# A change to a kernel

A Trainium2 kernel in raw Bass. Each change is traced through the code before it is run; then its result is given, and at the end why.

## The inputs

From the reference program:

~~~python
D_MODEL = 1024
BATCH = 1
SEQ = 256
DEPTH = 2
D_FF = 2816
NORM_EPS = 1e-6
LRU_WIDTH = 512
LRU_HEADS = 8
LRU_HEAD_DIM = LRU_WIDTH // LRU_HEADS
LRU_CONV_WIDTH = 4
LRU_C = 8.0
MLA_HEADS = 8
QK_NOPE_DIM = 64
QK_ROPE_DIM = 32
V_HEAD_DIM = 64
Q_LORA_RANK = 384
KV_LORA_RANK = 256
ROPE_THETA = 10000.0
Q_BLOCK = 128
CONV_CH = 512
CONV_WIDTH = 31
N_BRANCH = 3
IN_A = 2 * LRU_WIDTH
IN_B = Q_LORA_RANK + KV_LORA_RANK + QK_ROPE_DIM
IN_C = 2 * CONV_CH
IN_G = N_BRANCH * D_MODEL
D_IN = IN_A + IN_B + IN_C + IN_G
MAX_POS_OFFSET = 4096
N_HEADS = 16
HEAD_DIM = 64
ATTN_WIDTH = N_HEADS * HEAD_DIM
DILATED_PATTERNS = ((128, 1), (512, 4), (2048, 16))
N_GROUPS = len(DILATED_PATTERNS)
FOX_Q_BLOCK = 128
ROT_DIM = HEAD_DIM // 4
ROPE_THETA_2 = 500000.0
D_FF_2 = -(-8 * D_MODEL // (3 * 256)) * 256
RMS_EPS = 1e-6
NEG_INF = -1e30
N_MIXERS = 2
N_A_LAYERS = (DEPTH + 1) // 2
N_B_LAYERS = DEPTH // 2
_drawn_inputs = setup_inputs
def setup_inputs(seed=0):
    out = dict(first_inputs(seed))
    for name, value in second_inputs(seed + 1).items():
        if name != "x":
            out[name + "_2"] = value
    return out
def setup_inputs(seed=0):
    import zlib
    import numpy as np
    out = dict(_drawn_inputs(seed))
    spreads = {}
    factors = {'ffn1_norm': 3.658,
     'mix_norm': 2.968,
     'lru_b_gate': 8.0,
     'q_norm': 8.0,
     'kv_norm': 8.0,
     'conv_ln_g': 3.847,
     'conv_ln_b': 3.898,
     'ffn2_norm': 4.258,
     'a_norm_2': 6.989,
     'b_norm_2': 6.551,
     'ffn_norm_2': 2.667,
     'final_norm_2': 2.667}
    for name, (base, spread) in spreads.items():
        noise = np.random.default_rng([zlib.crc32(name.encode()), seed]).standard_normal(out[name].shape)
        drawn = base * np.exp(spread * noise) if base else spread * noise
        out[name] = __import__('jax').numpy.asarray(drawn.astype(out[name].dtype))
    for name, factor in factors.items():
        out[name] = (out[name] * factor).astype(out[name].dtype)
    return out
~~~

## The kernel

This version passes the check below. Parts that the changes do not touch are left out, as marked.

~~~python
from contextlib import ExitStack
import numpy as np
import concourse.bass as bass
from concourse import mybir
F32, F32R, BF16, I32 = mybir.dt.float32, mybir.dt.float32r, mybir.dt.bfloat16, mybir.dt.int32
ACT, ALU = mybir.ActivationFunctionType, mybir.AluOpType
AX = mybir.AxisListType.X
P = 128
S, D, DEPTH = 256, 1024, 2
RB = S // P
KT = D // P
FF = 2816
UNITS = FF // 256
W = 512
# ... lines 15 to 18 left out
HD, NH, GROUPS, ROT = 64, 16, 3, 16
# ... lines 20 to 29 left out
PAIRS = NH // 2
CHUNKS_OF_PAIR = [(t, g) for t in "qkv" for g in range(GROUPS)]
# ... lines 32 to 35 left out
def dil_run(u, kinds):
    at = [n for n, c in enumerate(dil_chunks(u)) if c[1] in kinds]
# ... lines 38 to 54 left out
FOX_TURNS = (NORM_TURNS + [(f"{qk}{n}", "act" if n % 2 == 0 else "dve") for qk in "qk" for n in range(8)]
             + [(f"o{n}", "split") for n in range(4)])
MIX_UNITS = [("glu", 2, "act"), ("val", 2, "act"), ("pa0", 2, "act"), ("pa1", 2, "act"), ("pb0", 2, "dve"), ("pb1", 1, "dve"),
             ("g00", 2, "dve"), ("uq0", 1, "act"), ("uq1", 1, "act"), ("uk", 1, "act"), ("uv", 0, "act"),
             ("g01", 2, "dve"), ("y00", 1, "dve"), ("y01", 1, "dve"),
             ("g10", 2, "dve"), ("g11", 2, "dve"), ("g20", 2, "dve"), ("g21", 2, "dve"),
# ... lines 61 to 67 stand in the diff
        self.names = [n for n, *_ in items]
        self.kind = {n: k for n, *_, k in items}
        self.items = items
    def place(self, name):
        return self.names.index(name)
    def upto(self, name, *kinds):
        return sum(self.kind[n] in kinds for n in self.names[:self.place(name) + 1])
# ... lines 75 to 78 left out
def turn_counts(turns):
    o = Order(turns)
    return {"turn": len(turns), "thi": o.total("split"), "tdve": o.total("split", "dve"), "tact": o.total("act")}
def unit_counts(units):
    o = Order(units)
    return {"unit": len(units), "udve": o.total("dve", "both"), "uact": o.total("act", "both"), "slot": sum(n for _, n, _ in units)}
COUNTS = {
    "ffn": {"slot": 3 * UNITS, **turn_counts(FFN_TURNS), "x": 4, "norm": 1, "ffn": 1, "gain": 1},
    "mix": {**unit_counts(MIX_UNITS), **turn_counts(MIX_TURNS), "x": 4, "norm": 1, "mix": 1, "gain": 1},
    "fin": {"x": 4, "norm": 1},
    "dil": {**unit_counts(DIL_UNITS), **turn_counts(DIL_TURNS), "x": 4, "norm": 1, "head": NH, "gain": 1},
    "fox": {**unit_counts(FOX_UNITS), **turn_counts(FOX_TURNS), "x": 4, "norm": 1, "head": NH, "gain": 1},
}
KEYS = ("slot", "turn", "thi", "tdve", "tact", "x", "norm", "gain", "ffn", "unit", "udve", "uact", "mix", "head")
LAYER = ("ffn", "mix", "ffn")
TAIL = ("dil", "ffn", "fox", "ffn", "fin")
class Base:
    def __init__(self, at, layer, first, final, ffn_scale):
        self.ffn_scale, self.layer = ffn_scale, layer
        self.first, self.final = first, final
        self.next, self.early = None, False
        self.by_residue = self.loads_final_gain = False
        self.slot, self.unit, self.udve, self.uact = at["slot"], at["unit"], at["udve"], at["uact"]
        self.turn, self.thi, self.tdve, self.tact = at["turn"], at["thi"], at["tdve"], at["tact"]
        self.x, self.norm, self.gain, self.ffn, self.mix, self.head = (at[k] for k in ("x", "norm", "gain", "ffn", "mix", "head"))
        self.ring, self.third = at["slot"] % 3, at["slot"] // 3
def bases():
    assert all(COUNTS[p].get("turn", 0) % 2 == 0 for p in COUNTS)
    at, phases = dict.fromkeys(KEYS, 0), []
    for n, p in enumerate(LAYER * DEPTH + TAIL):
        in_layers = n < len(LAYER) * DEPTH
        phases.append((p, Base(at, n // len(LAYER), first=in_layers and n % len(LAYER) == 0,
                               final=n >= len(LAYER) * DEPTH + len(TAIL) - 2, ffn_scale=0.5 if in_layers else 1.0)))
        at = {k: at[k] + COUNTS[p].get(k, 0) for k in KEYS}
    for (before, b), (p, after) in zip(phases, phases[1:]):
        after.by_residue = p == "dil"
# ... lines 115 to 118 left out
NSLOTS = bases()[1]["slot"]
# ... lines 120 to 134 left out
def program(nc, w_stream, gains, vecs, gate_w, chunks, b_f, fins, consts, x_in, positions, out):
    ctx = ExitStack()
    with ctx:
        def sb(name, shape, dt=F32):
            return ctx.enter_context(nc.sbuf_tensor(name, shape, dt))
        def sem(name):
            return ctx.enter_context(nc.semaphore(name))
# ... lines 142 to 158 left out
        psum = ctx.enter_context(nc.psum_tensor("psum", [P, 8, W], F32))
# ... lines 160 to 168 left out
        ss, rs, rs8, ss4, rs4 = sm(2), sm(2), sm(2), sm(4), sm(4)
        mhalf, lsc, lexp, lt = sm(8), sm(4), sm(4), sm(20)
        negmax, den, rden = sm(32), sm(32), sm(32)
        posf, bf_bc = sm(2), sm(NH)
# ... lines 173 to 215 left out
        x_q, x_k = region(0, RB, NH, HD + 2), region(2112, RB, NH, HD + 2)
# ... lines 217 to 221 left out
        x_lf = region(17664, 6, RB * NH)
        rscr = [region(o_junk + 256 * n, RB, MH, 16) for n in range(4)]
        loaded = [sem(f"loaded{r}") for r in range(3)]
        hi_done, lo_done, slot_used = sem("hi_done"), sem("lo_done"), sem("slot_used")
        turned, thi, tdve, tact = sem("turned"), sem("turn_hi"), sem("turn_dve"), sem("turn_act")
        x_done, ss_done, r_done = sem("x_done"), sem("ss_done"), sem("r_done")
        silu_done, h_row, ffn_out = sem("silu_done"), sem("h_row_done"), sem("ffn_out_in_psum")
        udve, uact = sem("unit_out_dve"), sem("unit_out_act")
# ... lines 230 to 261 left out
        bank = lambda b: psum[:, b]
        pair = lambda u: psum[:, 2 * (u % 2):2 * (u % 2) + 2]
        tbank = lambda t: psum[:, 6 + t % 2]
# ... lines 265 to 268 left out
            return (b.ring + i) % 3
        def third(b, i):
            return b.third + (b.ring + i) // 3
        def product_in(eng, b, units, name):
            eng.wait_ge(slot_used, b.slot + units.slots_upto(name))
        def unit_products(eng, b, j):
# ... lines 275 to 285 stand in the diff
            return psum[:, 4 + t // 2, (t % 2) * S:(t % 2 + 1) * S]
        def lru_gate(t):
            return psum[:, 6 + t // 2, (t % 2) * S:(t % 2 + 1) * S]
        def place(groups, bank0, h, rb):
            n = groups * (rb + 1) * P
            if groups == 1:
                return psum[:, bank0 + h % 2, rb * P:rb * P + n]
            if rb == 0:
                return psum[:, {4: 4, 6: 5}[bank0], 0:n]
            first_bank = {4: 2, 6: 6}[bank0]
            return psum[:, first_bank:first_bank + 2].rearrange("p a b -> p (a b)")[:, 0:n]
# ... lines 297 to 302 left out
                ins.then_inc(what, 2)
        def scores(groups, h, rb):
            return place(groups, 4, h, rb)
        def turned_p(groups, h, rb):
            return place(groups, 6, h, rb)
        def buffers(groups):
            return 2 if groups == 1 else 1
# ... lines 310 to 316 stand in the diff
            return ap.rearrange("p (c m) -> p c m", c=4) if b.by_residue else ap
        def dil_tiles(u, group):
            pair_, t, g = dil_chunks(u)[group[0]]
            first = "qk".index(t) * GROUPS + g
            return d_T[pair_ % 3][:, first:first + len(group)], [dil_chunks(u)[n][1] for n in group]
        def dil_bank(i):
# ... lines 323 to 326 left out
        def dil_turned_out(first):
            return psum[:, dil_bank(first), 0:P].rearrange("p (c m) -> p c m", c=2)
# ... lines 329 to 333 left out
        def _(sp):
# ... lines 335 to 347 left out
            sp.dma_start(bf_bc, b_f.partition_broadcast(P)).then_inc(rest_in, 16)
            sp.dma_start(gain_f[:], gains[sum("gain" in COUNTS[p] for p, _ in phases)]).then_inc(rest_in, 16)
            def load(b, i, more=0):
                sp.wait_ge(lo_done, b.slot + more + (i + 1))
                src = w_stream[bass.ds(b.slot + more + (i + 3), 1)].rearrange("a p n -> (a p) n")
                sp.dma_start(raw[:, ring(b, i)], src).then_inc(loaded[ring(b, i)], 16)
            def next_gain(b):
                sp.wait_ge(tdve, b.tdve + 4)
                src = gains[bass.ds(b.gain + 1, 1)].rearrange("a p n -> (a p) n")
                sp.dma_start(gain[:], src).then_inc(gain_in, 16)
            def ffn(b):
                for i in range(8):
                    load(b, i)
                if not b.final:
# ... lines 362 to 367 left out
                if b.loads_final_gain:
                    sp.wait_ge(x_done, b.x + 4)
                    sp.dma_start(gfin, fins[1 if b.final else 0].partition_broadcast(P)).then_inc(fin_in, 16)
# ... lines 371 to 400 left out
        def _(act):
            def split(b, i, more=0, thirds=0):
                r = ring(b, i + 2)
                act.wait_ge(loaded[r], (third(b, i + 2) + thirds - (ring(b, i + 2) == 0)) * 16 + 16)
                if not (i == 0 and isinstance(more, int)):
                    act.wait_ge(slot_used, b.slot + more + i)
# ... lines 407 to 447 left out
            def attention(b, heads, h0, groups, p_rows, p_cols, tail=lambda h: None):
                lag = buffers(groups)
                def turned_out(h):
# ... lines 451 to 453 left out
                    if groups == 1:
                        act.activation(p_cols[h % 2], psum[:, 6 + h % 2, 0:3 * P], ACT.Copy).then_inc(pt_act, 1)
# ... lines 456 to 469 left out
            def unit_wait(b, plan, name):
                product_in(act, b, plan, name)
            def ffn(b):
# ... lines 473 to 483 left out
                def silu(j):
                    unit_products(act, b, j)
                    for rb in range(RB):
                        act.activation(f_sg[:, rb], gate_up(b, j)[:, rb, 0:256], ACT.Silu, scale=rs[:, rb:rb + 1]).then_inc(silu_done, 1)
# ... lines 488 to 492 left out
                def unit(j, ahead=3):
                    split(b, -1, more=j * 3, thirds=j)
                    h_hi(j - 1)
                    split(b, 0, more=j * 3, thirds=j)
                    silu(j)
                    if ahead == 3:
                        split(b, 1, more=j * 3, thirds=j)
# ... lines 500 to 520 left out
            def mix(b):
                plan, units, M = Order(MIX_TURNS), Order(MIX_UNITS), b.mix
                done = [0]
                def upto(i):
                    while done[0] <= i:
                        split(b, done[0])
                        done[0] += 1
# ... lines 528 to 535 left out
                def rows(name, dst, scale):
                    if name == "uk":
                        act.wait_ge(uk_in, M + 1)
                    else:
                        unit_wait(b, units, name)
# ... lines 541 to 575 left out
                def turned_out(p):
                    for h in (2 * p, 2 * p + 1):
# ... lines 578 to 580 left out
                        act.activation(ptm[h % 2], psum[:, 6 + h % 2, 0:3 * P], ACT.Copy).then_inc(mla_pt, 1)
                def o_hi(p):
                    act.wait_ge(mla_pv, M * MPAIRS + p + 1)
                    act.activation(latT[:, 0, p], psum[:, 6, 0:S], ACT.Copy).then_inc(mla_hi, 1)
# ... lines 585 to 701 left out
            def dil(b):
# ... lines 703 to 710 left out
                def rows(u):
                    c0, c1 = (n * P for n in dil_run(u, "qk"))
                    unit_wait(b, units, f"u{u}")
# ... lines 714 to 746 left out
                for k in range(2 * NDIL):
                    u, half = divmod(k, 2)
# ... lines 749 to 780 left out
            def fox(b):
                plan = Order(FOX_TURNS)
                units = Order(FOX_UNITS)
                done = [0]
                def upto(i):
                    while done[0] <= i:
                        split(b, done[0])
                        done[0] += 1
# ... lines 789 to 795 left out
                act.activation(x_lf[:, 1], x_lf[:, 0], ACT.Exp, scale=-1.0).then_inc(fox_act, 1)
                upto(2)
                def heads_out(t, dst, half):
                    for n in range(4 * half, 4 * half + 4, 2):
# ... lines 800 to 802 left out
                for t, row, dst, scale in (("q", x_q, x_qT, rs8), ("k", x_k, x_kT, rs)):
                    for n in range(2):
                        u = units.place(f"{t}{n}")
                        unit_wait(b, units, f"{t}{n}")
                        for rb in range(RB):
                            ins = act.activation(row[:, rb, 8 * n:8 * n + 8, 0:HD], pair(u)[:, rb].rearrange("p (h d) -> p h d", d=HD),
                                                 ACT.Copy, scale=scale[:, rb:rb + 1])
                        ins.then_inc(uact, 1)
                        if t == "q" and n == 0:
                            act.wait_ge(fox_pe, 1)
# ... lines 813 to 821 stand in the diff
                upto(13)
                for n in range(2, 4):
                    hi_turns(b, plan, f"o{n}", xTh[:, 2 * n:2 * n + 2])
                upto(COUNTS["fox"]["slot"] - 2)
                next_norm(b)
                upto(COUNTS["fox"]["slot"] - 1)
            def fin(b):
# ... lines 829 to 835 left out
                def out_left(rb):
                    act.wait_ge(r_done, b.norm + rb + 1)
                    act.wait_ge(xg_done, 4 + 2 * rb + 2)
                    act.activation(x[:, rb, 0:W], d_x[:, rb, 0:W], ACT.Copy, scale=rs[:, rb:rb + 1]).then_inc(out_act, 1)
# ... lines 840 to 851 left out
        def _(dve):
            TS, TT, STT = dve.tensor_scalar, dve.tensor_tensor, dve.scalar_tensor_tensor
            def split(b, i, more=0):
                r = ring(b, i + 2)
                dve.wait_ge(hi_done, b.slot + more + (i + 3))
# ... lines 857 to 865 left out
            def norm_lo(b, half):
                for n in (2 * half, 2 * half + 1):
                    dve.wait_ge(thi, b.thi + (n + 1))
                    for i in range(2):
                        t = 2 * n + i
                        ins = STT(in_order(b, xTl[:, t]), by_token(b, tbank(n)[:, i * S:(i + 1) * S]), gain[:, t:t + 1],
                                  in_order(b, xTh[:, t].bitcast(F32)), ALU.mult, ALU.subtract)
                    ins.then_inc(tdve, 1)
            def lo_turns(b, plan, name, lo, hi, gains_=None, at_=None):
# ... lines 875 to 877 left out
                if gains_ is None:
                    TT(lo, src[:, 0:tiles * S].rearrange("p (t s) -> p t s", s=S), hi.bitcast(F32), ALU.subtract).then_inc(tdve, 1)
                else:
                    for i in range(tiles):
                        ins = STT(lo[:, i], src[:, i * S:(i + 1) * S], gains_[i], hi[:, i].bitcast(F32), ALU.mult, ALU.subtract)
                    ins.then_inc(tdve, 1)
            def copy_turn(b, plan, name, dst, parts):
                dve.wait_ge(turned, b.turn + (plan.place(name) + 1))
                dve.tensor_copy(dst, tbank(plan.place(name))[0:parts].rearrange("p (t s) -> p t s", s=S)).then_inc(tdve, 1)
# ... lines 887 to 904 left out
            def residual(u0, scale, ready, quarters):
                for c, rb in quarters:
                    ready(c, rb)
                    xs = x[:, rb, c * W:(c + 1) * W]
                    STT(xs, pair(u0 + c)[:, rb], scale, xs, ALU.mult, ALU.add).then_inc(x_done, 1)
# ... lines 910 to 951 left out
            def unit_wait(b, plan, name):
                product_in(dve, b, plan, name)
            def ffn(b):
# ... lines 955 to 971 left out
                def h_lo(j):
                    for rb in range(RB):
                        dve.wait_ge(thi, b.thi + j * 2 + (5 + rb))
                        rows = slice(rb * P, (rb + 1) * P)
                        TT(h_of(b, j, 1)[:, :, rows], psum[:, 6 + rb, 0:256].rearrange("p (t s) -> p t s", s=P),
                           h_of(b, j, 0)[:, :, rows].bitcast(F32), ALU.subtract).then_inc(tdve, 1)
                def unit(j, ahead=3):
                    split(b, -1, more=j * 3)
                    h_lo(j - 1)
                    split(b, 0, more=j * 3)
                    h_rows(j)
                    if ahead == 3:
                        split(b, 1, more=j * 3)
# ... lines 985 to 991 left out
                def ready(c, rb):
                    if c == 1 and rb == 1:
                        dve.wait_ge(slot_used, b.slot + 3 * UNITS)
# ... lines 995 to 1019 left out
            def mix(b):
                plan, units, M = Order(MIX_TURNS), Order(MIX_UNITS), b.mix
                done = [0]
                def upto(i):
                    while done[0] <= i:
                        split(b, done[0])
                        done[0] += 1
# ... lines 1027 to 1046 left out
                def biased(name, c, dst):
                    u, n = units.place(name), CHUNKS[c][1]
                    unit_wait(b, units, name)
# ... lines 1050 to 1053 left out
                    ins.then_inc(udve, 1)
# ... lines 1055 to 1061 left out
                def merge(n):
                    name, c = f"y{n // 2}{n % 2}", n % 2
                    unit_wait(b, units, name)
                    dve.wait_ge(g_sig, M * 6 + (n + 1))
                    cols, g, y = slice(c * W, (c + 1) * W), g_row[:, G_BUFFER[n]], pair(units.place(name))
                    if n < 2:
                        TT(merged[:, :, cols], y, g, ALU.mult).then_inc(udve, 1)
# ... lines 1069 to 1071 left out
                    TT(g, y, g, ALU.mult).then_inc(udve, 1)
                    dve.drain()
                    TT(merged[:, :, cols], merged[:, :, cols], g, ALU.add).then_inc(merged_done if n >= 4 else merged_two, 1)
# ... lines 1075 to 1098 left out
                def o_lo(p):
                    dve.wait_ge(mla_hi, M * MPAIRS + p + 1)
                    TT(latT[:, 1, p], psum[:, 6, 0:S], latT[:, 0, p].bitcast(F32), ALU.subtract).then_inc(mla_lo, 1)
                dve.wait_ge(vec_in, M * 16 + 16)
                lam = vec_("lam", 0, 4)
                STT(lt[:, 0:4], lam, -1.0, lam, ALU.mult, ALU.max).then_inc(lam_dve, 1)
# ... lines 1105 to 1118 left out
                for n in range(2):
# ... lines 1120 to 1124 left out
                    ins.then_inc(tdve, 1)
# ... lines 1126 to 1208 left out
                TT(cacc, cacc, over(psum[:, 4, 0:S], 4), ALU.subtract).then_inc(cent_done, 1)
                upto(26)
                dve.wait_ge(var_in, M + 1)
                TS(crs[:, 0], psum[:, 5, 0:S], EPS, None, ALU.add).then_inc(vare_done, 1)
# ... lines 1213 to 1235 left out
                ready = lambda c, rb: dve.wait_ge(slot_used, b.slot + 35 + c)
# ... lines 1237 to 1240 left out
            def dil(b):
                plan, units = Order(DIL_TURNS), Order(DIL_UNITS)
                norm_lo(b, 1)
                def v_out(u):
# ... lines 1245 to 1254 left out
                    ins.then_inc(udve, 1)
                def tiles_out(u, n):
# ... lines 1257 to 1265 left out
                    if len(set(kinds)) == 1:
                        TS(dst, src, HD ** -0.5 if kinds[0] == "q" else 1.0, None, ALU.mult).then_inc(tdve, 1)
                    else:
                        TS(dst[:, 0], src[:, 0], HD ** -0.5, None, ALU.mult)
                        dve.tensor_copy(dst[:, 1], src[:, 1]).then_inc(tdve, 1)
# ... lines 1271 to 1290 left out
                dve.tensor_copy(rs_res, psum[:, 4, 0:RB]).then_inc(rs_moved, 1)
                dve.drain()
                for k in range(2, 2 * NDIL):
                    u, half = divmod(k, 2)
                    if k - 2 in DIL_TWO:
                        o_lo(DIL_TWO[k - 2])
                    if half == 0 and u:
# ... lines 1298 to 1306 left out
                    if half and u:
# ... lines 1308 to 1326 left out
                def ready(c, rb):
                    dve.wait_ge(slot_used, b.slot + k + 3 + c)
                def normed_residual(c):
                    for rb in range(RB):
                        ready(c, rb)
                        cols = slice(c * W, (c + 1) * W)
                        STT(x[:, rb, cols], d_x[:, rb, cols], rs_f[:, rb:rb + 1], pair(units.place("wo0") + c)[:, rb],
                            ALU.mult, ALU.add).then_inc(x_done, 1)
# ... lines 1335 to 1338 left out
            def fox(b):
                plan, units = Order(FOX_TURNS), Order(FOX_UNITS)
                done = [0]
                def upto(i):
                    while done[0] <= i:
                        split(b, done[0])
                        done[0] += 1
                if not b.early:
                    norm_lo(b, 0)
# ... lines 1348 to 1357 stand in the diff
                dve.wait_ge(fox_act, 1)
                TS(x_lf[:, 2], x_lf[:, 2], 0.0, None, ALU.min)
                log1p(x_lf[:, 3], x_lf[:, 1], x_lf[:, 4], x_lf[:, 5], x_lf[:, 0], (-1.0, x_lf[:, 2])).then_inc(fox_dve, 1)
                for idx, (t, dst) in enumerate((("q", x_qT), ("q", x_qT), ("k", x_kT), ("k", x_kT))):
                    half = idx % 2
                    upto(2 * idx + 3)
                    for n in range(4 * half + 1, 4 * half + 4, 2):
                        copy_turn(b, plan, f"{t}{n}", dst[0:HD + 2, 2 * n:2 * n + 2], HD + 2)
                def v_out(n):
                    unit_wait(b, units, f"v{n}")
                    for rb in range(RB):
                        ins = TS(x_v[:, rb, n * W:(n + 1) * W], pair(units.place(f"v{n}"))[:, rb], rs[:, rb:rb + 1], None, ALU.mult)
                    ins.then_inc(udve, 1)
# ... lines 1371 to 1373 left out
                def more(h):
                    if h == 1:
                        v_out(1)
                    if h == NH:
                        for n in range(2):
                            lo_turns(b, plan, f"o{n}", xTl[:, 2 * n:2 * n + 2], xTh[:, 2 * n:2 * n + 2], at_=4 + n)
                attention(b, NH, 0, 1, x_pt, x_o, more=more)
# ... lines 1381 to 1383 left out
                def ready(c, rb):
                    dve.wait_ge(slot_used, b.slot + last + c)
# ... lines 1386 to 1390 left out
            def fin(b):
                for rb in range(RB):
                    dve.wait_ge(r_done, b.norm + rb + 1)
                    dve.drain()
                    TS(x[:, rb, W:], d_x[:, rb, W:], rs[:, rb:rb + 1], None, ALU.mult).then_inc(out_dve, 1)
# ... lines 1396 to 1401 left out
        def _(pool):
            TS, TT = pool.tensor_scalar, pool.tensor_tensor
# ... lines 1404 to 1406 left out
            def rms(b):
                wait(ss_done, b.norm * 2 + 2)
                TS(rs, ss, 1.0 / D, EPS, ALU.mult, ALU.add)
# ... lines 1410 to 1412 left out
                TS(rs8, rs, HD ** -0.5, None, ALU.mult).then_inc(r_done, 1)
            def double_rms(b):
# ... lines 1415 to 1429 left out
                TT(rs, rs, rs_f, ALU.mult).then_inc(r_done, 1)
# ... lines 1431 to 1438 left out
            def mix(b):
# ... lines 1440 to 1459 left out
                def with_conv_bias(c):
# ... lines 1461 to 1467 left out
                    TT(merged[:, :, cols], merged[:, :, cols], bias_g, ALU.add).then_inc(bias_merged, 1)
                    pool.drain()
                wait(tdve, b.tdve + plan.upto("val1", "split", "dve"))
# ... lines 1471 to 1511 left out
            def fox(b):
                wait(x_done, b.x + 4)
                pool.memset(x_q[:, :, :, HD:HD + 1], 1.0)
                pool.memset(x_k[:, :, :, HD + 1:HD + 2], 1.0).then_inc(fox_ones, 1)
# ... lines 1516 to 1550 left out
            TS(ang[:, 1], ang[:, 1], -1.0, np.pi / 2, ALU.mult, ALU.add).then_inc(trig_pool, 1)
# ... lines 1552 to 1571 left out
        def _(pe):
            def use(b, i, kts, cols, hi, lo, ready, dst, start, stop, more=0, order=None, done=None):
                r = ring(b, i)
                first = isinstance(i, int) and isinstance(more, int) and b.slot + more + i == 0
                if not first:
                    pe.wait_ge(lo_done, b.slot + more + (i + 1))
                for n, (kt, at_) in enumerate(kts):
                    if first and n < 3:
                        pe.wait_ge(piece_lo, n + 1)
                    elif first:
                        pe.wait_ge(lo_done, 1)
                    ready(kt)
                    for rb in range(RB):
                        rows = slice(rb * P, (rb + 1) * P)
                        for k, (s, w) in enumerate(((hi, whi), (hi, wlo), (lo, whi))):
                            ins = pe.matmul(dst(rb), s(kt)[:, rows], w[:, r, at_:at_ + cols],
                                            start=start and n == 0 and k == 0, stop=stop and n == len(kts) - 1 and k == 2)
                return ins
            def norm_turn(b, n):
                pe.wait_ge(x_done, b.x + (2 if n < 2 else 4))
                if n >= 2 or b.early:
                    pe.wait_ge(tdve, b.tdve + (n - 1))
# ... lines 1594 to 1601 left out
            def x_ready(b):
                def ready(kt):
                    if kt == 2:
                        norm_turn(b, 2)
                        norm_turn(b, 3)
                    if kt % 2 == 0:
                        pe.wait_ge(tdve, b.tdve + (kt // 2 + 1))
                return ready
            xh, xl = (lambda kt: xTh[:, kt]), (lambda kt: xTl[:, kt])
            never = lambda kt: None
            def ffn(b):
                if not b.early:
                    norm_turns(b)
                def up(i, half, ready=never, more=0, j=1):
                    ins = use(b, i, [(4 * half + k, k * W) for k in range(4)], W, xh, xl, ready, lambda rb: gate_up(b, j)[:, rb],
                              half == 0, half == 1, more=more)
                    ins.then_inc(slot_used, 1)
                def down_block(i, j, c, rb, more=0, start=False, stop=False):
                    pe.wait_ge(tdve, b.tdve + j * 2 + 6)
                    pe.wait_ge(lo_done, b.slot + more + (i + 1))
# ... lines 1622 to 1628 left out
                def down(i, j, more=0, first=False):
# ... lines 1630 to 1632 left out
                    ins.then_inc(slot_used, 1)
                def turn_h(j):
                    for rb in range(RB):
                        pe.wait_ge(tdve, b.tdve + j * 2 + (3 + rb))
# ... lines 1637 to 1639 left out
                def unit(j, first=False):
                    if not first:
                        pe.wait_ge(h_row, b.ffn * UNITS + j)
                    up(-1, 0, more=j * 3)
                    if first:
                        pe.wait_ge(h_row, b.ffn * UNITS + j)
                    turn_h(j - 1)
                    up(0, 1, more=j * 3)
                    down(1, j - 1, more=j * 3, first=first)
                def last_units():
# ... lines 1650 to 1655 left out
                    if not b.next:
# ... lines 1657 to 1663 left out
                        down_block(before, j - 1, 1, 1).then_inc(slot_used, 1)
                        down_block(last, j, 0, 1, stop=True).then_inc(ffn_out, 1)
                        down_block(last, j, 1, 1, stop=True).then_inc(slot_used, 1)
# ... lines 1667 to 1674 left out
                    down_block(before, j - 1, 1, 1).then_inc(slot_used, 1)
                    norm_turns(b.next)
                    down_block(last, j, 1, 0, stop=True).then_inc(ffn_out, 1)
                    down_block(last, j, 1, 1, stop=True).then_inc(slot_used, 1)
# ... lines 1679 to 1684 left out
            def turn(b, plan, name, parts, at_=None):
                t = plan.place(name)
                dst = tbank(t) if at_ is None else bank(at_)
                if t >= 2:
# ... lines 1689 to 1691 left out
                    else:
                        pe.wait_ge(tdve, b.tdve + plan.upto(before, "split", "dve"))
# ... lines 1694 to 1696 left out
            def turns_left(b, plan, name):
                pe.wait_ge(tact, b.tact + plan.upto(name, "act"))
                pe.wait_ge(tdve, b.tdve + plan.upto(name, "split", "dve"))
            def units_left(b, units, name):
                pe.wait_ge(uact, b.uact + units.upto(name, "act"))
                pe.wait_ge(udve, b.udve + units.upto(name, "dve"))
            def unit_free(b, units, name):
                u = units.place(name)
                if u >= 2:
# ... lines 1706 to 1708 left out
                    elif units.kind[before] == "dve":
                        pe.wait_ge(udve, b.udve + units.upto(before, "dve"))
            def whole(b, units, name, i, slots, cols, hi, lo, ready, k_per_slot=4, between=None, col0=0):
                unit_free(b, units, name)
                u = units.place(name)
                for s in range(slots):
                    kts = [(s * k_per_slot + k, k * cols) for k in range(k_per_slot)]
                    ins = use(b, i + s, kts, cols, hi, lo, ready, lambda rb: pair(u)[:, rb, 0:cols], s == 0, s == slots - 1)
                    ins.then_inc(slot_used, 1)
                    if s == 0 and between:
                        between()
            def attention(b, heads, h0, groups, p_rows, p_cols, q_of, k_of, masks, v_of, before_pv=lambda: None):
# ... lines 1721 to 1747 left out
                def pv(h, rb):
                    round_ = (h - h0) // 8
# ... lines 1750 to 1762 left out
                def first_scores():
# ... lines 1764 to 1785 left out
            def mix(b):
# ... lines 1787 to 1789 left out
                x_in_place = x_ready(b)
# ... lines 1791 to 1890 left out
                def latents_out(kt):
                    if kt in (0, 2):
                        pe.wait_ge(tdve, b.tdve + plan.upto(f"lat{kt // 2}", "split", "dve"))
                whole(b, units, "uq0", 13, 1, QR, lath, latl, latents_out, k_per_slot=3)
                whole(b, units, "uq1", 14, 1, QR, lath, latl, never, k_per_slot=3)
                pe.wait_ge(tdve, b.tdve + plan.upto("lat3", "split", "dve"))
# ... lines 1897 to 1919 left out
                def out(c, kt):
                    if kt % 2 == 0 and c == 0:
                        pe.wait_ge(tdve, b.tdve + plan.upto(f"m{kt // 2}", "split", "dve"))
# ... lines 1923 to 1926 left out
                    if kt % 4 == 3:
                        ins.then_inc(slot_used, 1)
# ... lines 1929 to 1942 left out
            def dil(b):
# ... lines 1944 to 1955 left out
                def scores_of(first):
                    pair_, blk = dil_item(first)[0] // 2, dil_item(first)[1]
                    if first % 4 == 0:
                        u = dil_unit_of(pair_, "k", GROUPS - 1)
                        for n in range(len(dil_groups(u))):
                            if n == 0:
                                pe.wait_ge(tact, b.tact + plan.upto(f"t{u}.0", "act"))
                            else:
                                pe.wait_ge(tdve, b.tdve + plan.upto(f"t{u}.1", "dve", "split"))
                        if len(dil_groups(u)) == 1:
                            pe.wait_ge(tdve, b.tdve + plan.upto(f"t{u}.0", "dve", "split"))
# ... lines 1967 to 1983 left out
                def pv(first):
                    pair_, blk = dil_item(first)[0] // 2, dil_item(first)[1]
                    if first % 4 == 0:
                        pe.wait_ge(udve, b.udve + units.upto(f"u{dil_unit_of(pair_, 'v', GROUPS - 1)}", "both"))
# ... lines 1988 to 2005 left out
                for u in range(NDIL):
                    if u >= 2:
                        pe.wait_ge(uact, b.uact + units.upto(f"u{u - 2}", "act", "both"))
                        pe.wait_ge(udve, b.udve + units.upto(f"u{u - 2}", "both"))
                    for half in range(2):
                        i = 2 * u + half
                        for n in range(4):
                            kt = 4 * half + n
                            ins = step(i, n, xh, xl, kt, lambda rb: pair(u)[:, rb], kt == 0, kt == 7, ready=never if u else first_ready)
                            if n == 3:
                                ins.then_inc(slot_used, 1)
# ... lines 2017 to 2021 left out
                            if n == 1:
                                if half and u:
# ... lines 2024 to 2033 left out
                pe.wait_ge(udve, b.udve + units.upto(f"u{u - 1}", "both"))
                def out(c, kt):
                    pe.wait_ge(item_out, 2 * kt + 2)
                    return step(i + 2 * (kt // 4) + c, kt % 4, oh, ol, kt, lambda rb: pair(u + c)[:, rb], kt == 0, kt == 7)
# ... lines 2038 to 2041 left out
                out(0, 3).then_inc(slot_used, 1)
# ... lines 2043 to 2049 left out
                out(1, 3).then_inc(slot_used, 1)
# ... lines 2051 to 2057 left out
                out(0, 7).then_inc(slot_used, 1)
                out(1, 4)
                out(1, 5)
                norm_turns(b.next)
                out(1, 6)
                out(1, 7).then_inc(slot_used, 1)
            def fox(b):
                plan, units = Order(FOX_TURNS), Order(FOX_UNITS)
# ... lines 2066 to 2072 stand in the diff
                    pe.matmul(psum[:, 4, 0:NH], con_("upper"), lf[:, 0], start=True, stop=True)
                    pe.matmul(psum[:, 4, NH:2 * NH], con_("upper"), lf[:, 1], start=True, stop=False)
                    pe.matmul(psum[:, 4, NH:2 * NH], ones[:], lf[:, 0], start=False, stop=True).then_inc(fox_pe, 1)
                def turns(t, src, half):
                    def go():
                        pe.wait_ge(uact, b.uact + units.upto(f"{t}{half}", "act"))
                        if t == "q" and half == 0:
                            pe.wait_ge(fox_act, 2)
                            pe.wait_ge(fox_ones, 1)
                        for n in range(4 * half, 4 * half + 4):
                            turn(b, plan, f"{t}{n}", [(i * S + rb * P, src[:, rb, 2 * n + i]) for i in range(2) for rb in range(RB)])
                    return go
# ... lines 2085 to 2095 stand in the diff
                                            for i in range(2) for rb in range(RB)], at_)
                def first_o(h):
                    if h >= NH and h < NH + 2:
                        pe.wait_ge(o_done, o_base + 1)
                        o_turn(h - NH, at_=4 + h - NH)
                o_base = o_count[0]
                run(first=2, tail=first_o)
                def out(c, k):
                    u = units.place(f"wo{c}")
                    def ready(kt):
                        if kt % 2 == 0:
                            pe.wait_ge(tdve, b.tdve + plan.upto(f"o{kt // 2}", "split", "dve"))
                        if c == 1 and kt == 6:
                            norm_turns(b.next)
                    ins = use(b, 13 + 2 * k + c, [(4 * k + n, n * W) for n in range(4)], W, xh, xl, ready, lambda rb: pair(u)[:, rb], k == 0, k == 1)
                    ins.then_inc(slot_used, 1)
# ... lines 2112 to 2126 left out
def weight_slots(a):
    def unit(w, c0, c1, per=4):
        n = w.shape[0] // P
        for k in range(0, n, per):
            yield tiles_of(w, range(k, min(k + per, n)), c0, c1)
    def ffn(w1, w2):
        def up(j):
            gu = np.concatenate([w1[:, 256 * j:256 * (j + 1)], w1[:, FF + 256 * j:FF + 256 * (j + 1)]], axis=1)
            yield from unit(gu, 0, W)
        def down(j):
            yield tiles_of(w2, (2 * j, 2 * j + 1), 0, D)
        yield from up(0)
        for j in range(1, UNITS):
            yield from up(j)
            yield from down(j - 1)
        yield from down(UNITS - 1)
    def mix(n):
# ... lines 2144 to 2146 left out
        yield from unit(w, pc0 + W, pc0 + 2 * W)
        yield from unit(w, pc0, pc0 + W)
        yield from unit(w, 0, W)
        yield from unit(w, W, 2 * W)
        yield from unit(w, pb0, pb0 + W)
        yield from unit(w, pb0 + W, pc0, per=KT)
        def gate(n):
            yield from unit(w, pg0 + n * W, pg0 + (n + 1) * W)
        def branch(out_w):
            for c in range(2):
                yield from unit(a[out_w][n], c * W, (c + 1) * W)
        yield from gate(0)
        for c in range(2):
            yield from unit(a["w_uq"][n], QR * c, QR * (c + 1), per=3)
        ukv = a["w_ukv"][n].reshape(KVR, MH, NOPE + VD)
        ukv = np.concatenate([ukv[:, :, :NOPE].reshape(KVR, -1), ukv[:, :, NOPE:].reshape(KVR, -1)], axis=1)
        yield from unit(ukv, 0, D, per=2)
        yield from gate(1)
        yield from branch("lru_w_out")
        for g in range(2, 6):
            yield from gate(g)
        yield from branch("mla_w_o")
        yield from branch("conv_w_out")
        for k in range(2):
            for c in range(2):
                yield tiles_of(a["w_out"][n], range(4 * k, 4 * k + 4), c * W, (c + 1) * W)
    for n in range(DEPTH):
        yield from ffn(a["ffn1_w1"][n], a["ffn1_w2"][n])
        yield from mix(n)
        yield from ffn(a["ffn2_w1"][n], a["ffn2_w2"][n])
    w = a["a_w_in_2"][0].reshape(D, GROUPS, 3, PAIRS, P)
    for u in range(NDIL):
        yield from unit(np.concatenate([w[:, g, "qkv".index(t), pair_] for pair_, t, g in dil_chunks(u)], axis=1), 0, W)
    w = a["a_w_out_2"][0]
    for k in range(2):
        for c in range(2):
# ... lines 2183 to 2190 stand in the diff
        for c in range(2):
            yield tiles_of(w, range(4 * k, 4 * k + 4), c * W, (c + 1) * W)
    yield from ffn(a["ffn_w_gu_2"][1], a["ffn_w_down_2"][1])
def shape_constants():
    i = np.arange(P)
    con = np.zeros((P, NCON), np.float32)
# ... lines 2197 to 2273 left out
~~~

## The check

Each version is built for the chip and then run in the instruction-level simulator with its race detector on. The run must end, and the outputs must be finite and agree with the reference within bounds. A version can fail by a data race, a semaphore race, a deadlock, NaN or inf, wrong values, a read of memory that it has not written, or a refusal by the build. The simulator fills memory that was never written with NaN and refuses most reads of bytes that still belong to an earlier tile.

## Change 1, to the kernel above

~~~diff
--- before.py
+++ after.py
@@ -61,7 +61,7 @@
              ("y10", 1, "dve"), ("y11", 1, "dve"), ("y20", 1, "dve"), ("y21", 1, "dve"),
              ("wo0", 2, "x"), ("wo1", 2, "x")]
 DIL_UNITS = [(f"u{n}", 2, "both" if dil_run(n, "v") else "act") for n in range(NDIL)] + [("wo0", 2, "x"), ("wo1", 2, "x")]
-FOX_UNITS = ([("f", 1, "dve")] + [(f"{t}{n}", 2, "dve" if t == "v" else "act") for t in "qkv" for n in range(2)]
+FOX_UNITS = ([("q0", 3, "act")] + [(f"{t}{n}", 2, "dve" if t == "v" else "act") for t in "qkv" for n in range(2)][1:]
              + [("wo0", 2, "x"), ("wo1", 2, "x")])
 class Order:
     def __init__(self, items):
@@ -275,11 +275,13 @@
             eng.wait_ge(slot_used, b.slot + (2 if isinstance(j, int) and j == 0 else j * 3 + 1))
         def gate_up(b, j):
             if isinstance(j, int) and j == 0:
-                return pair(1 if b.final else 0)
+                return pair(0)
             return psum[:, 4:6]
         def h_of(b, j, part):
             t0 = 2 if isinstance(j, int) and j == UNITS - 1 else 0
             return braT[:, part, t0:t0 + 2]
+        def fox_f(rb):
+            return psum[:, 4 + rb, 0:NH]
         def mla_scores(h, rb):
             return psum[:, 6 + h % 2, rb * P:rb * P + (rb + 1) * P]
         def conv_acc(t):
@@ -310,7 +312,7 @@
         def output_lag(groups):
             return 4 if groups == 1 else 2
         def o_banks(groups, round_):
-            return psum[:, 2 - 2 * (round_ % 2):4 - 2 * (round_ % 2)] if groups == 1 else psum[:, 0:2]
+            return psum[:, 2 * (round_ % 2):2 + 2 * (round_ % 2)] if groups == 1 else psum[:, 0:2]
         def by_token(b, ap):
             return ap.rearrange("p (m c) -> p c m", c=4) if b.by_residue else ap
         def in_order(b, ap):
@@ -813,9 +815,9 @@
                             c = psum[:, 4, 0:RB * NH].rearrange("p (r h) -> p r h", r=RB)
                             act.activation(x_q[:, :, :, HD + 1], c, ACT.Copy)
                             act.activation(x_k[:, :, :, HD], c, ACT.Copy, scale=-1.0).then_inc(fox_act, 1)
-                        upto(2 * u + 1)
+                        upto(2 * u + 3)
                         heads_out(t, dst, n)
-                        upto(2 * u + 2)
+                        upto(2 * u + 4)
                 upto(12)
                 first_o = lambda n: hi_turns(b, plan, f"o{n}", xTh[:, 2 * n:2 * n + 2], at_=4 + n)
                 attention(b, NH, 0, 1, x_p, x_pt, tail=lambda h: first_o(h - (NH - 2)))
@@ -1348,10 +1350,9 @@
                 norm_lo(b, 1)
                 upto(0)
                 dve.wait_ge(r_done, b.norm + 1)
-                unit_wait(b, units, "f")
+                dve.wait_ge(slot_used, b.slot + 2)
                 for rb in range(RB):
-                    ins = STT(x_lf[:, 2, rb * NH:(rb + 1) * NH], pair(0)[:, rb, 0:NH], rs[:, rb:rb + 1], bf_bc, ALU.mult, ALU.add)
-                ins.then_inc(udve, 1)
+                    STT(x_lf[:, 2, rb * NH:(rb + 1) * NH], fox_f(rb), rs[:, rb:rb + 1], bf_bc, ALU.mult, ALU.add)
                 dve.drain()
                 STT(x_lf[:, 0], x_lf[:, 2], -1.0, x_lf[:, 2], ALU.mult, ALU.max).then_inc(fox_dve, 1)
                 upto(1)
@@ -2066,7 +2067,17 @@
                 o_count[0] = 0
                 if not b.early:
                     norm_turns(b)
-                whole(b, units, "f", 0, 1, NH, xh, xl, x_ready(b), k_per_slot=KT)
+                x_in_place = x_ready(b)
+                q0 = pair(units.place("q0"))
+                def q0_half(i, half):
+                    use(b, i, [(4 * half + k, k * W) for k in range(4)], W, xh, xl, never if half else x_in_place, lambda rb: q0[:, rb],
+                        half == 0, half == 1).then_inc(slot_used, 1)
+                def x_turned(kt):
+                    if kt >= 4 and kt % 2 == 0:
+                        pe.wait_ge(tdve, b.tdve + (kt // 2 + 1))
+                q0_half(0, 0)
+                use(b, 1, [(k, k * NH) for k in range(KT)], NH, xh, xl, x_turned, fox_f, True, True).then_inc(slot_used, 1)
+                q0_half(2, 1)
                 def sums():
                     pe.wait_ge(fox_dve, 2)
                     lf = x_lf[:, 3].rearrange("p (r h) -> p r h", r=RB)
@@ -2085,11 +2096,10 @@
                 first_scores, run = attention(b, NH, 0, 1, x_p, x_pt, lambda h, g: x_qT[0:HD + 2, h], lambda h, g: x_kT[0:HD + 2, h],
                                               (maskb[:, P:2 * P], maskb[:, 0:2 * P]), lambda h, g, kb: x_v[:, kb, h * HD:(h + 1) * HD],
                                               before_pv=lambda: units_left(b, units, "v1"))
-                todo = [None, turns("q", x_q, 0), turns("q", x_q, 1), turns("k", x_k, 0), turns("k", x_k, 1), first_scores]
-                for n, name in enumerate(("q0", "q1", "k0", "k1", "v0", "v1")):
-                    whole(b, units, name, 1 + 2 * n, 2, W, xh, xl, never, between=todo[n])
-                    if n == 0:
-                        sums()
+                todo = [turns("q", x_q, 0), turns("q", x_q, 1), turns("k", x_k, 0), turns("k", x_k, 1), first_scores]
+                sums()
+                for n, name in enumerate(("q1", "k0", "k1", "v0", "v1")):
+                    whole(b, units, name, 3 + 2 * n, 2, W, xh, xl, never, between=todo[n])
                 turns_left(b, plan, "k7")
                 def o_turn(n, at_=None):
                     turn(b, plan, f"o{n}", [(i * S + rb * P, x_o[:, rb, (2 * n + i) * P:(2 * n + i + 1) * P])
@@ -2183,8 +2193,11 @@
             yield tiles_of(w, range(4 * k, 4 * k + 4), c * W, (c + 1) * W)
     yield from ffn(a["ffn_w_gu_2"][0], a["ffn_w_down_2"][0])
     w = a["b_w_in_2"][0]
+    first, second = unit(w, 0, W)
+    yield first
     yield from unit(w, 3 * NH * HD, 3 * NH * HD + NH, per=KT)
-    for c in range(6):
+    yield second
+    for c in range(1, 6):
         yield from unit(w, c * W, (c + 1) * W)
     w = a["b_w_out_2"][0]
     for k in range(2):
~~~

### Trace

1. The diff in order.
- `FOX_UNITS`: unit "f" (1 slot) goes; "q0" becomes 3 slots at place 0. Unit parity, banks and the udve count change.
- `gate_up(b, 0)`: always `pair(0)`, banks 0-1; the final ffn used banks 2-3.
- `fox_f(rb)`: new, bank 4+rb, columns 0:16.
- `o_banks` for `groups == 1`: round 0 moves from banks 2-3 to 0-1, round 1 from 0-1 to 2-3.
- ACT fox: `upto(2 * u + 3)` and `upto(2 * u + 4)`.
- DVE fox: waits `slot_used` at `b.slot + 2`, reads `fox_f`, and loses one `udve` increment.
- PE fox: q0 first half on slot 0, f on slot 1, q0 second half on slot 2; `sums()` directly after; the list starts at q1.
- `weight_slots`: first half of q0, then f, then second half.

2. Slot totals. Old: 1 + 6·2 + 2·2 = 17. New: 3 + 5·2 + 4 = 17. The slice `[1:]` drops the generated q0, leaving q1, k0, k1, v0, v1. `slots_upto` gives q0 3, q1 5, k0 7, k1 9, v0 11, v1 13, all as before. PE uses slots 3+2n, so 3-4, 5-6, 7-8, 9-10, 11-12, and `out` starts at 13. `NSLOTS` and the ring phase of the final ffn stay put.

3. Does the host stream match? `unit(w, 0, W)` has n = 8 and per = 4, so it yields exactly two tiles and the unpacking works. The order is q0 kt 0-3, f (kt 0-7 at k·16), q0 kt 4-7. PE reads slot 0 with `(4 * half + k, k * W)`, slot 1 with `(k, k * NH)`, slot 2 with half 1. The columns agree. `range(1, 6)` supplies the rest.

4. Do q0's products see finished x tiles? In slot 0, kt 0 waits `b.tdve + 1`. At kt 2 `x_in_place` runs `norm_turn` 2 and 3 (waits x_done +4, tdve +1 and +2), then waits tdve +2. In slot 1, `x_turned` waits tdve +3 at kt 4 and +4 at kt 6. Slot 2 uses `never` for kt 4-7, but the waits at slot 1 sit earlier on the same queue. On DVE, `norm_lo(b, 1)`, which makes tdve +3 and +4, precedes `upto(0)` and the new wait, so PE is not held by it.

5. Is f's PSUM place free? In the preceding ffn, banks 4-5 hold `gate_up(b, j)` for j > 0. ACT reads them in `silu` and DVE in `h_rows`; the h transposes of the last unit need the h rows, which `pe.wait_ge(h_row, ...)` covers in the printed unit. The last-unit lines are left out, but its products need h through the same chain. The transposes use banks 6-7 and the outputs banks 0-3. Fox's first write to bank 4 also follows x_done +4, after the whole ffn output was read. No printed ffn access remains open on banks 4-5.

6. Accumulation across the interleaving: q0 starts in banks 0 and 1 at slot 0 and stops at slot 2, while f opens with `True, True` in banks 4 and 5. The Trainium skill on PSUM says that the first matmul of a group clears the written bits of its own 2 KiB bank only. q0's bits survive, so slot 2 adds. Each f row block has its own bank, so the rb alternation inside `use` does no damage.

7. f's reader. `dve.wait_ge(slot_used, b.slot + 2)` is met by the increment on the last f matmul. Meanwhile PE goes on to banks 0-1 for slot 2, which is no collision with DVE on banks 4-5. Then `sums()` overwrites bank 4 columns 0:32. It waits `fox_dve` 2; DVE drained after the two STT reads and before the instruction that gives `fox_dve` 1. The bank 4 write is ordered after the reads. `x_lf[:, 2]` is still written before the drain.

8. Could the waits form a cycle? PE slot 2 needs lo_done +3, given by DVE `upto(0)`, which needs hi_done +3 from ACT split(0), with no slot_used wait of this phase. DVE then waits slot_used +2: PE's slots 0 and 1 need lo_done +1 and +2 only. Next, `upto(1)` needs ACT split(1), which waits slot_used +1, met after slot 0. ACT's Exp precedes its `upto(2)`; split(2) waits +2. `fox_dve` 2 follows, `sums()` runs, and ACT's `fox_pe` wait is met. PE q1 needs slots 3 and 4, which are splits 1 and 2. Lines 789 to 795 on ACT are left out and unchanged; nothing later than slot_used +2 can be needed there for the old order either, since f was slot 0 and Exp preceded `upto(2)`. There is no cycle in the printed lines.

9. ACT indices: old u for q0 was 1, giving 3 and 4; new u is 0, giving 3 and 4. For k1, old u = 4 gave 9 and 10; new u = 3 gives 9 and 10. They are identical.

10. Unit banks: q0 0-1, q1 2-3, k0 0-1, k1 2-3, v0 0-1, v1 2-3, wo0 0-1, wo1 2-3. `unit_free` for k0 looks at q0, kind act, and waits uact +1; v0 looks at k0 (+3), v1 at k1 (+4). q0 and q1 take no such wait. Banks 0-1 were the ffn's c = 0 output, read before x_done +2, exactly where f wrote before. Banks 2-3 for q1 follow x_done +4 from kt 2.

11. udve: DVE now increments for v0 and v1 only. `Order` counts two "dve" units, `COUNTS` derives from it, and `units_left(b, units, "v1")` waits udve +2. The removed increment and the removed unit match; later phases' bases follow.

12. Attention: `2 * r : 2 + 2 * r` gives 0:2 for round 0 and 2:4 for round 1, legal slices. Old: round 0 on v0's banks, round 1 on v1's. New: v0's 0-1, then v1's 2-3. `before_pv` covers both being read. Scores are in banks 4-5 and turned P in 6-7, untouched. wo0 again shares banks with round 0 and wo1 with round 1, so the ordering carries over by renaming. The residual lines 1386 to 1390 are left out; dil's printed form uses `units.place("wo0")`.

13. Final ffn: its first up products go to `pair(0)`, wo0's banks. The transposes for the next phase wait x_done +2, which is c = 0 of fox's residual on banks 0-1. wo1, still being read, is in banks 2-3. Leaving `pair(1)` would have collided; the change follows the parity. mix (wo0 at place 22) and dil (18 units, so place 18) are even and used `pair(0)` already. Down products into banks 0-1 come after the h_row wait.

14. Weighing: no fault appears. The riskiest new access is f in banks 4-5 between q0's halves. It is closed by `dve.wait_ge(slot_used, b.slot + 2)` for the read and by `pe.wait_ge(fox_dve, 2)` for the reuse. What remains open is a left-out line that fixes a fox bank or still names "f". The forecast is a pass.

Verdict before the run: it passes the check (chance of passing: 88 in 100).

### Result

The version passed the check.

## Why change 1 passed

A near version failed with a data race:

~~~text
PsumBankConflict: PSUM bank conflict (core 0): DVE READ(psum) and the earlier PE WRITE(psum) both use PSUM bank 2, partitions 0-31, and nothing orders them: the earlier instruction is PE instruction #8582 and engine DVE is only synchronized with PE instructions through #8579.
Prior Instruction I-12724 :  PE Matmult out=[dt.float32@psum_set+1024:[[4096, 128], [1, 512]]] in=[dt.float32r@whi_set:[[6144, 128], [1, 512]], dt.float32r@xTl_set:[[2048, 128], [1, 128]]] start_tensor_calc=False stop_tensor_calc=False tile_size=(128, 128) tile_position=(0, 0) 
[cut]
~~~

From that version to this one:

~~~diff
--- before.py
+++ after.py
@@ -276,5 +276,5 @@
         def gate_up(b, j):
             if isinstance(j, int) and j == 0:
-                return pair(1 if b.final else 0)
+                return pair(0)
             return psum[:, 4:6]
         def h_of(b, j, part):
~~~

The change makes fox's unit count even: `FOX_UNITS` goes from nine entries to eight, so wo0 moves from place 7 to 6 and from banks 2-3 to 0-1, and wo1 moves to banks 2-3. The final ffn's first products must go to the pair whose residual is already read. Apart from the `lo_done` waits for their weights, their first two k-tiles wait only for `norm_turn` 0 and 1, that is `b.x + 2`, and `b.tdve + 1`; `b.x + 4` is first waited for at `kt == 2`. `x_done` +2 means that wo0's banks are read, so `return pair(0)` holds.

The near version kept `pair(1 if b.final else 0)`, banks 2-3. Its message names a PE write at `psum_set+1024`, which is bank 2 at 512 fp32 per bank, with `whi` and `xTl`, and a DVE read of bank 2 ordered only through PE #8579. #8582 is likely the third product of kt 0, row block 0, after wo1's last matmul #8579; the DVE read is likely wo1's residual.

The deciding rule comes from the message and the PSUM page: two engines on one bank and quadrant need an order. The semaphore counts come from the code. For f, the wait on `slot_used` +2 orders its read, and its own banks 4-5 keep its start from clearing q0's written bits.

The trace in hindsight. The forecast was right. Step 13 decided it: it derived that `pair(1)` would collide with wo1's unread banks, which is the near version's failure. Recounted: 17 slots on both sides, `upto` 3 and 4 for q0, 9 and 10 for k1, wo0 at place 22 in mix. Step 14 ranked f in banks 4-5 as riskiest; the near run shows that the pair of `gate_up` was at least as tight. Step 8 rested on a guess about ACT lines 789 to 795, step 5 on left-out last-unit lines, and step 12 on left-out residual lines; step 13's count of 18 dil units is likewise derived, not printed. The pass settles those doubts for the simulator; no chip run is shown.

To carry over. When a change adds or removes a unit in a list whose index parity picks PSUM banks, recompute the banks of the last units and check that the next phase's first write goes to the pair whose reads its semaphore wait already covers.
